# A change to a kernel

A Trainium2 kernel in Tile. Each change is traced through the code before it is run; then its result is given, and at the end why.

## The reference

~~~python
import jax, jax.numpy as jnp
from jax import lax
import numpy as np
D_MODEL = 1024
BATCH = 1
SEQ = 1024
DEPTH = 1
CHUNK = 64
Q_BLOCK = 128
A_HEADS = 8
A_HEAD_DIM = D_MODEL // 16
A_WIDTH = A_HEADS * A_HEAD_DIM
POOL_WINDOWS = (2, 4, 8, 16)
POOL_GROUPS = len(POOL_WINDOWS)
POOL_WIDTH = D_MODEL // 4
POOL_GROUP_DIM = POOL_WIDTH // POOL_GROUPS
CONV_WIDTH = D_MODEL // 4
CONV_K = 3
N_BRANCH = 3
MIX_WIDTH = A_WIDTH + POOL_WIDTH + CONV_WIDTH
D_FF = 4 * D_MODEL
RMS_EPS = 1e-6
NEG_INF = -1e30
IN_COLS = 3 * A_WIDTH + A_HEADS + POOL_WIDTH + 3 * CONV_WIDTH + N_BRANCH * D_MODEL
kernel_name = 'hybrid_fox_pool_conv_block'
def rmsnorm(x, g):
    xf = x.astype(jnp.float32)
    y = xf * lax.rsqrt(jnp.mean(xf * xf, axis=-1, keepdims=True) + RMS_EPS)
    return (y * g.astype(jnp.float32)).astype(x.dtype)
def forgetting_attention(q, k, v, f_logit):
    b, s, h, dh = q.shape
    q = q.transpose(0, 2, 1, 3)
    k = k.transpose(0, 2, 1, 3)
    v = v.transpose(0, 2, 1, 3)
    log_f = jax.nn.log_sigmoid(f_logit.astype(jnp.float32))
    cum_f = jnp.cumsum(log_f, axis=1).transpose(0, 2, 1)
    scale = dh ** -0.5
    outs = []
    for i in range(s // Q_BLOCK):
        qs, qe = i * Q_BLOCK, (i + 1) * Q_BLOCK
        qb = q[:, :, qs:qe]
        kb = k[:, :, :qe]
        vb = v[:, :, :qe]
        logits = jnp.einsum('bhqd,bhkd->bhqk', qb, kb).astype(jnp.float32) * scale
        logits = logits + cum_f[:, :, qs:qe, None] - cum_f[:, :, None, :qe]
        causal = jnp.arange(qs, qe)[:, None] >= jnp.arange(qe)[None, :]
        logits = jnp.where(causal[None, None], logits, NEG_INF)
        p = jax.nn.softmax(logits, axis=-1).astype(v.dtype)
        outs.append(jnp.einsum('bhqk,bhkd->bhqd', p, vb))
    o = jnp.concatenate(outs, axis=2)
    return o.transpose(0, 2, 1, 3).reshape(b, s, h * dh)
def pool_mixer(u, w_pool, pool_scale):
    b, s, _ = u.shape
    uf = u.astype(jnp.float32)
    cs = jnp.cumsum(uf, axis=1)
    groups = []
    for g, w in enumerate(POOL_WINDOWS):
        sl = slice(g * POOL_GROUP_DIM, (g + 1) * POOL_GROUP_DIM)
        cs_g = cs[..., sl]
        lagged = jnp.pad(cs_g, ((0, 0), (w, 0), (0, 0)))[:, :s]
        count = jnp.minimum(jnp.arange(1, s + 1, dtype=jnp.float32), float(w))
        groups.append((cs_g - lagged) / count[None, :, None] - uf[..., sl])
    p = jnp.stack(groups, axis=2).astype(u.dtype)
    y = jnp.einsum('bsgc,gcd->bsgd', p, w_pool).reshape(b, s, POOL_WIDTH)
    return y * pool_scale
def short_conv(h, b_gate, c_gate, conv_w):
    u = c_gate * h
    y = lax.conv_general_dilated(
        u, conv_w[:, None, :].astype(u.dtype), window_strides=(1,), padding=[(CONV_K - 1, 0)],
        dimension_numbers=('NWC', 'WIO', 'NWC'), feature_group_count=CONV_WIDTH)
    return b_gate * y
def hybrid_layer(x, c, w_ada, b_ada, g_mix_pre, g_mix_post, g_ff_pre, g_ff_post, w_in, b_f,
                 w_pool, pool_scale, conv_w, w_branch, w_out, w_ff1, w_ff2):
    b, s, d = x.shape
    mod = jax.nn.silu(c) @ w_ada + b_ada
    shift_m, scale_m, gate_m, shift_f, scale_f, gate_f = jnp.split(mod, 6, axis=-1)
    h = rmsnorm(x, g_mix_pre) * (1.0 + scale_m[:, None]) + shift_m[:, None]
    z = h @ w_in
    sizes = [A_WIDTH, A_WIDTH, A_WIDTH, A_HEADS, POOL_WIDTH, CONV_WIDTH, CONV_WIDTH, CONV_WIDTH]
    cuts = [int(v) for v in np.cumsum(sizes)]
    q, k, v, fl, pu, ch, cb, cc, gl = jnp.split(z, cuts, axis=-1)
    heads = (b, s, A_HEADS, A_HEAD_DIM)
    br_a = forgetting_attention(q.reshape(heads), k.reshape(heads), v.reshape(heads), fl + b_f)
    br_b = pool_mixer(pu, w_pool, pool_scale)
    br_c = short_conv(ch, cb, cc, conv_w)
    gates = jax.nn.sigmoid(gl).reshape(b, s, N_BRANCH, d)
    wa = w_branch[:A_WIDTH]
    wb = w_branch[A_WIDTH:A_WIDTH + POOL_WIDTH]
    wc = w_branch[A_WIDTH + POOL_WIDTH:]
    merged = gates[:, :, 0] * (br_a @ wa) + gates[:, :, 1] * (br_b @ wb) + gates[:, :, 2] * (br_c @ wc)
    y = merged @ w_out
    x = x + gate_m[:, None] * rmsnorm(y, g_mix_post)
    h2 = rmsnorm(x, g_ff_pre) * (1.0 + scale_f[:, None]) + shift_f[:, None]
    y2 = jnp.square(jax.nn.relu(h2 @ w_ff1)) @ w_ff2
    return x + gate_f[:, None] * rmsnorm(y2, g_ff_post)
def setup_inputs(seed: int = 0) -> dict:
    key = jax.random.key(seed)
    ks = jax.random.split(key, 20)
    def nrm(k, shape, std):
        return jax.random.normal(k, shape, jnp.float32) * std
    d = D_MODEL
    branch_row_scale = jnp.concatenate([
        jnp.full((A_WIDTH,), A_WIDTH ** -0.5, jnp.float32),
        jnp.full((POOL_WIDTH,), POOL_WIDTH ** -0.5, jnp.float32),
        jnp.full((CONV_WIDTH,), CONV_WIDTH ** -0.5, jnp.float32)])
    return {
        'x': nrm(ks[0], (BATCH, SEQ, d), 1.0),
        'c': nrm(ks[1], (BATCH, d), 1.0),
        'w_ada': nrm(ks[2], (DEPTH, d, 6 * d), 0.5 * d ** -0.5),
        'b_ada': nrm(ks[3], (DEPTH, 6 * d), 0.02),
        'g_mix_pre': 1.0 + nrm(ks[4], (DEPTH, d), 0.05),
        'g_mix_post': 1.0 + nrm(ks[5], (DEPTH, d), 0.05),
        'g_ff_pre': 1.0 + nrm(ks[6], (DEPTH, d), 0.05),
        'g_ff_post': 1.0 + nrm(ks[7], (DEPTH, d), 0.05),
        'w_in': nrm(ks[8], (DEPTH, d, IN_COLS), d ** -0.5),
        'b_f': 3.0 + nrm(ks[9], (DEPTH, A_HEADS), 0.1),
        'w_pool': nrm(ks[10], (DEPTH, POOL_GROUPS, POOL_GROUP_DIM, POOL_GROUP_DIM), POOL_GROUP_DIM ** -0.5),
        'pool_scale': 1.0 + nrm(ks[11], (DEPTH, POOL_WIDTH), 0.1),
        'conv_w': nrm(ks[12], (DEPTH, CONV_K, CONV_WIDTH), CONV_K ** -0.5),
        'w_branch': nrm(ks[13], (DEPTH, MIX_WIDTH, d), 1.0) * branch_row_scale[None, :, None],
        'w_out': nrm(ks[14], (DEPTH, d, d), d ** -0.5),
        'w_ff1': nrm(ks[15], (DEPTH, d, D_FF), d ** -0.5),
        'w_ff2': nrm(ks[16], (DEPTH, D_FF, d), D_FF ** -0.5),
    }
def reference(x, c, w_ada, b_ada, g_mix_pre, g_mix_post, g_ff_pre, g_ff_post, w_in, b_f,
              w_pool, pool_scale, conv_w, w_branch, w_out, w_ff1, w_ff2):
    for l in range(DEPTH):
        x = hybrid_layer(x, c, w_ada[l], b_ada[l], g_mix_pre[l], g_mix_post[l], g_ff_pre[l], g_ff_post[l],
                         w_in[l], b_f[l], w_pool[l], pool_scale[l], conv_w[l], w_branch[l], w_out[l],
                         w_ff1[l], w_ff2[l])
    return x
_drawn_inputs = setup_inputs
def setup_inputs(seed=0):
    import zlib
    import numpy as np
    out = dict(_drawn_inputs(seed))
    spreads = {}
    factors = {'g_mix_post': 3.491,
     'g_ff_pre': 3.494,
     'g_ff_post': 4.117,
     'b_f': 64.0,
     'pool_scale': 3.445}
    for name, (base, spread) in spreads.items():
        noise = np.random.default_rng([zlib.crc32(name.encode()), seed]).standard_normal(out[name].shape)
        drawn = base * np.exp(spread * noise) if base else spread * noise
        out[name] = __import__('jax').numpy.asarray(drawn.astype(out[name].dtype))
    for name, factor in factors.items():
        out[name] = (out[name] * factor).astype(out[name].dtype)
    return out
~~~

## The kernel

This version passes the check below.

~~~python
from contextlib import ExitStack
import concourse.bass as bass
import concourse.tile as tile
from concourse import mybir
from concourse.masks import make_identity
from concourse._compat import with_exitstack
F32 = mybir.dt.float32
F32R = mybir.dt.float32r
BF16 = mybir.dt.bfloat16
AF = mybir.ActivationFunctionType
ALU = mybir.AluOpType
P = 128
S = 1024
D = 1024
KT = D // P
NT = S // P
NH = 8
DH = 64
HALF = 512
DFF = 4096
NF = DFF // P
EPS = 1e-6
NEG = -1e30
VA = 4 * DH + NH
VB = 4 * DH
CHS = (2,) * 14 + (4,)
XE = "GGAAGAVA"
PLAN = {
    0: "h1", 5: "q1 k1", 14: "p0 q2 b1 m0", 22: "p1 q3 m1",
}
ORDER = (0, 2, 3, 1)
DEPTH = 2
ATT = "GGGM"
POOL_SPLIT_END = 20
C_BADA, C_GMPRE, C_GMPOST, C_GFPRE, C_GFPOST, C_PS, C_CW = 0, 48, 56, 64, 72, 80, 82
N_COLS = 88
@with_exitstack
def kernel_body(
    ctx: ExitStack,
    tc: tile.TileContext,
    x: bass.AP,
    c: bass.AP,
    w_ada: bass.AP,
    cols: bass.AP,
    b_f: bass.AP,
    w_in: bass.AP,
    w_va: bass.AP,
    w_vb: bass.AP,
    w_pool: bass.AP,
    w_branch: bass.AP,
    w_out: bass.AP,
    w_ff1: bass.AP,
    w_ff2: bass.AP,
    out: bass.AP,
):
    nc = tc.nc
    V, A, G, T = nc.vector, nc.scalar, nc.gpsimd, nc.tensor
    const = ctx.enter_context(tc.tile_pool(name="const", bufs=1))
    small = ctx.enter_context(tc.tile_pool(name="small", bufs=4))
    big = ctx.enter_context(tc.tile_pool(name="big", bufs=1))
    psum = ctx.enter_context(tc.tile_pool(name="psum", bufs=1, space=bass.MemoryType.PSUM))
    dram = ctx.enter_context(tc.tile_pool(name="dram", bufs=1, space=bass.MemoryType.DRAM))
    BUFS = {"H": 16, "B": 16, "M": 8, "raw": 2, "whi": 2, "wlo": 2, "G": 4}
    PBUFS = {"mm": 3, "s": 2, "pt": 1, "pu": 1, "av": 1}
    two = [False, 0]
    uid = [0]
    def sb(tag, dtype=F32, shape=(P, 1024), name=None):
        uid[0] += 1
        return big.tile(list(shape), dtype, tag=tag, name=f"{name or tag}_{uid[0]}", bufs=BUFS[tag])
    def ps(tag, shape=(P, HALF)):
        if tag == "pt" and two[0]:
            two[1] ^= 1
            tag = ("pt", "pu")[two[1]]
        uid[0] += 1
        return psum.tile(list(shape), F32, tag=tag, name=f"ps_{tag}_{uid[0]}", bufs=PBUFS[tag])
    def f32(ap):
        return ap.bitcast(F32)
    def split(hi, lo, src):
        A.activation(hi, src, AF.Copy)
        V.tensor_tensor(out=lo, in0=src, in1=f32(hi), op=ALU.subtract)
    def pool_split(hi, lo, src):
        G.tensor_scalar(hi, src, 1.0, 0.0, op0=ALU.mult, op1=ALU.add)
        G.tensor_tensor(out=lo, in0=src, in1=f32(hi), op=ALU.subtract)
    def mixed_split(hi, lo, src):
        G.tensor_scalar(hi, src, 1.0, 0.0, op0=ALU.mult, op1=ALU.add)
        with tc.high_priority():
            V.tensor_tensor(out=lo, in0=src, in1=f32(hi), op=ALU.subtract)
    def early_split(hi, lo, src):
        with tc.high_priority():
            A.activation(hi, src, AF.Copy)
        G.tensor_tensor(out=lo, in0=src, in1=f32(hi), op=ALU.subtract)
    def load_w(src, parts=split, tag=None, rtag=None):
        raw = sb(rtag or tag or "raw", name="wr")
        nc.sync.dma_start(raw, src)
        hi = sb(tag or "whi", F32R, name="whi")
        lo = sb(tag or "wlo", F32R, name="wlo")
        parts(hi, lo, raw)
        return hi, lo
    ccol = const.tile([P, KT], F32, name="ccol")
    nc.sync.dma_start(ccol, c)
    x_t = [None] * NT
    def load_x(t):
        x_t[t] = sb("B", name="x")
        nc.sync.dma_start(x_t[t], x[t])
    for t in range(4):
        load_x(t)
    colt = const.tile([P, N_COLS], F32, name="colt")
    nc.sync.dma_start(colt, cols)
    bfb = const.tile([P, NH], F32, name="bfb")
    nc.sync.dma_start(bfb, b_f.broadcast_to([P, NH]))
    zero = const.tile([P, 1], F32, name="zero")
    V.memset(zero, 0.0)
    epst = const.tile([P, 1], F32, name="epst")
    V.memset(epst, 0.25 * EPS)
    misc = sb("B", name="misc")
    ones = misc[:, 0:P]
    V.memset(ones, 1.0)
    ident = const.tile([P, P], F32, name="ident")
    make_identity(nc, ident)
    tri = misc[:, P:2 * P]
    G.memset(tri, 1.0)
    G.affine_select(out=tri, in_=tri, compare_op=ALU.is_ge, fill=0.0, base=0,
                    pattern=[[1, P]], channel_multiplier=-1)
    identb = const.tile([P, P], BF16, name="identb")
    G.tensor_copy(identb, ident)
    maskb = const.tile([P, P], BF16, name="maskb")
    G.memset(maskb, 0.0)
    G.affine_select(out=maskb, in_=maskb, compare_op=ALU.is_ge, fill=NEG, base=0,
                    pattern=[[-1, P]], channel_multiplier=1)
    modc = const.tile([P, 48], F32, name="modc")
    am = const.tile([P, 8], F32, name="am")
    af = const.tile([P, 8], F32, name="af")
    inv = const.tile([P, 2, 16], F32, name="inv")
    for i in range(16):
        G.memset(inv[:, :, i:i + 1], float(i + 1))
    for g in range(4):
        r0 = (g % 2) * 64
        sl = inv[r0:r0 + 64, g // 2, :]
        G.tensor_scalar(sl, sl, float(2 << g), None, op0=ALU.min)
    V.reciprocal(inv, inv)
    sc = const.tile([P, KT], F32, name="sc")
    ec = const.tile([P, KT], F32, name="ec")
    A.activation(ec, ccol, AF.Exp, scale=-1.0)
    sq_i = A.activation(am, ec, AF.Sqrt)
    V.tensor_scalar(sc, ec, 1.0, None, op0=ALU.add)
    V.reciprocal(sc, sc)
    V.tensor_tensor(out=sc, in0=sc, in1=ccol, op=ALU.mult)
    cb = sb("G", name="cb")
    for n in range(2):
        pcb = ps("pt")
        for i in range(4):
            k = 4 * n + i
            T.matmul(pcb[:, i * P:(i + 1) * P], sc[:, k:k + 1].broadcast_to([P, P]), ident, start=True, stop=True)
        cb_i = V.tensor_copy(cb[:, n * HALF:(n + 1) * HALF], pcb)
    wpb = const.tile([P, 2, P], F32, name="wpb")
    G.memset(wpb, 0.0)
    br_d = dram.tile([KT, P, S], F32, name="br_d")
    x2_d = dram.tile([NT, P, D], F32, name="x2_d")
    nck_d = dram.tile([NH, S], F32, name="nck_d")
    gr_d = dram.tile([2, D], F32, name="gr_d")
    cb_d = dram.tile([1, D], F32, name="cb_d")
    cbs = [cb]
    def ada(i, tag):
        w = sb(tag, name="wa")
        nc.sync.dma_start(w, w_ada[i])
        V.tensor_tensor_reduce(out=w, in0=w, in1=cbs[0], scale=1.0, scalar=colt[:, C_BADA + i:C_BADA + i + 1],
                               op0=ALU.mult, op1=ALU.add, accum_out=modc[:, i:i + 1])
    def rstd(ssq, r):
        n = ssq.shape[-1]
        u, w, q = (small.tile([P, n], F32, tag=f"r{i}", name="ru") for i in range(3))
        A.activation(u, ssq, AF.Sqrt, bias=epst, scale=0.25 / D)
        V.tensor_scalar(w, ssq, 0.25 / D, 0.25 * EPS, op0=ALU.mult, op1=ALU.add)
        V.reciprocal(q, u)
        for i in range(n):
            cs = slice(i, i + 1)
            V.scalar_tensor_tensor(out=w[:, cs], in0=w[:, cs], scalar=q[:, cs], in1=u[:, cs],
                                   op0=ALU.mult, op1=ALU.add)
        return V.reciprocal(r, w)
    ssq = const.tile([P, NT], F32, name="ssq")
    rs0 = const.tile([P, NT], F32, name="rs0")
    hT = [[sb("H", F32R, name=f"hT{k}{i}") for i in range(2)] for k in range(KT)]
    wvA = [None] * 4
    wvB = [None] * 4
    fl = const.tile([P, NT, NH], F32, name="fl")
    vS = [None] * NT
    def norm_half(hf):
        sq = sb("B" if hf else "raw", name="sq")
        for t in range(4 * hf, 4 * hf + 4):
            with tc.issue_after(sq_i.ins):
                A.activation(sq, x_t[t], AF.Square, accum_out=ssq[:, t:t + 1])
        after, last_a = cb_i, None
        for t0 in range(4 * hf, 4 * hf + 4, 2):
            with tc.issue_after(after.ins):
                r_i = rstd(ssq[:, t0:t0 + 2], rs0[:, t0:t0 + 2])
            if hf == 0:
                after = r_i
            for t in (t0, t0 + 1):
                r, xt = rs0[:, t:t + 1], x_t[t]
                if XE[t] == "V":
                    i = V.tensor_scalar(xt, xt, r, None, op0=ALU.mult)
                    after = i if hf == 0 else after
                elif XE[t] == "A":
                    last_a = A.activation(xt, xt, AF.Copy, scale=r)
                else:
                    G.tensor_scalar(xt, xt, r, 0.0, op0=ALU.mult, op1=ALU.add)
        return after, last_a
    def hT_half(hf, k):
        p = ps("pt")
        for i in range(4):
            T.transpose(p[:, i * P:(i + 1) * P], x_t[4 * hf + i][:, k * P:(k + 1) * P], ident)
        h = sb("G", name="h32", shape=(P, HALF))
        A.activation(h, p, AF.Identity, bias=modc[:, k:k + 1], scale=am[:, k:k + 1])
        cs = slice(hf * HALF, (hf + 1) * HALF)
        A.activation(hT[k][0][:, cs], h, AF.Copy)
        V.tensor_tensor(out=hT[k][1][:, cs], in0=h, in1=f32(hT[k][0][:, cs]), op=ALU.subtract)
    def v_chain(t, part, tag):
        n = VA if part == 0 else VB
        p = ps(tag)
        tk = slice(t * P, (t + 1) * P)
        for k in range(KT):
            w = (wvA, wvB)[part][k // 2]
            wh, wl = w[:, k % 2, 0, :], w[:, k % 2, 1, :]
            hh, hl = hT[k][0][:, tk], hT[k][1][:, tk]
            T.matmul(p[:, :n], hh, wh, start=(k == 0), stop=False)
            T.matmul(p[:, :n], hh, wl, start=False, stop=False)
            T.matmul(p[:, :n], hl, wh, start=False, stop=(k == KT - 1))
        if part == 0:
            vS[t] = sb("B", F32R, (P, NH, 2, DH), name="vS")
            V.tensor_tensor(out=fl[:, t, :], in0=p[:, VB:VA], in1=bfb, op=ALU.add)
        hs = slice(4 * part, 4 * part + 4)
        pv = p[:, 0:VB].rearrange("p (h d) -> p h d", h=4)
        A.activation(vS[t][:, hs, 0, :], pv, AF.Copy)
        V.tensor_tensor(out=vS[t][:, hs, 1, :], in0=pv, in1=f32(vS[t][:, hs, 0, :]), op=ALU.subtract)
    xv_i, xa_i = norm_half(0)
    uw = [None] * 3
    U_LOADS = {0: (0, 11, pool_split, None), 2: (1, 10, early_split, None), 4: (2, 12, early_split, "B")}
    for k in range(KT):
        with tc.issue_after(xv_i.ins):
            ada(8 + k, "B")
            ada(k, "B")
        V.scalar_tensor_tensor(out=am[:, k:k + 1], in0=modc[:, 8 + k:9 + k], scalar=1.0,
                               in1=colt[:, C_GMPRE + k:C_GMPRE + k + 1], op0=ALU.add, op1=ALU.mult)
        if k % 2 == 0:
            wvA[k // 2] = sb("M", F32R, (P, 2, 2, VA), name="wva")
        raw = sb("raw", name="wvr", shape=(P, VA))
        nc.sync.dma_start(raw, w_va[k])
        pool_split(wvA[k // 2][:, k % 2, 0, :], wvA[k // 2][:, k % 2, 1, :], raw)
        hT_half(0, k)
        if k in U_LOADS:
            with tc.issue_after(xa_i.ins):
                i, m, parts, tag = U_LOADS[k]
                uw[i] = load_w(w_in[m], parts, tag, "B")
    def load_wvb(k2):
        raw = sb("raw", name="wvr", shape=(P, 2, VB))
        nc.sync.dma_start(raw, w_vb[k2])
        wvB[k2] = sb("M", F32R, (P, 2, 2, VB), name="wvb")
        (split if k2 % 2 else pool_split)(wvB[k2][:, :, 0, :], wvB[k2][:, :, 1, :], raw)
    for i in (0, 2):
        load_x(4 + i)
        load_x(5 + i)
        load_wvb(i)
        load_wvb(i + 1)
    nc.sync.dma_start(cb_d, cb[0:1, :])
    for g in range(4):
        r0 = (g % 2) * 64
        nc.sync.dma_start(wpb[r0:r0 + 64, g // 2, r0:r0 + 64], w_pool[g])
    def gemm_T(wts, rhs, ks, hf, tag):
        p = ps(tag)
        cs = slice(hf * HALF, (hf + 1) * HALF)
        wh, wl = wts
        n = len(ks)
        for i, (kw, kr) in enumerate(ks):
            a, b = wh[:, kw * P:(kw + 1) * P], wl[:, kw * P:(kw + 1) * P]
            r0, r1 = rhs[kr][0][:, cs], rhs[kr][1][:, cs]
            T.matmul(p, a, r0, start=(i == 0), stop=False)
            T.matmul(p, a, r1, start=False, stop=False)
            T.matmul(p, b, r0, start=False, stop=(i == n - 1))
        return p
    K8 = [(k, k) for k in range(KT)]
    def conv_taps(m, u, y, hf):
        cw = [colt[:, C_CW + 3 * m + j:C_CW + 3 * m + j + 1] for j in range(3)]
        a, b = hf * HALF, (hf + 1) * HALF
        V.tensor_scalar(y[:, a:b], u[:, a:b], cw[2], None, op0=ALU.mult)
        for d in (1, 2):
            lo = max(a, d)
            V.scalar_tensor_tensor(out=y[:, lo:b], in0=u[:, lo - d:b - d], scalar=cw[2 - d], in1=y[:, lo:b],
                                   op0=ALU.mult, op1=ALU.add)
    def conv0_half(hf):
        cs = slice(hf * HALF, (hf + 1) * HALF)
        A.activation(cu0[:, cs], gemm_T(uw[1], hT, K8, hf, "s"), AF.Copy)
        V.tensor_tensor(out=cu0[:, cs], in0=gemm_T(uw[0], hT, K8, hf, "av"), in1=cu0[:, cs], op=ALU.mult)
        pb = gemm_T(uw[2], hT, K8, hf, "pu")
        conv_taps(0, cu0, cy0, hf)
        V.tensor_tensor(out=cy0[:, cs], in0=pb, in1=cy0[:, cs], op=ALU.mult)
    for t, tag in zip(range(4), ("mm", "mm", "mm", "s")):
        v_chain(t, 0, tag)
    cu0 = sb("G", name="cu")
    cy0 = sb("B", name="cy")
    conv0_half(0)
    norm_half(1)
    for t, tag in zip(range(4), ("mm", "mm", "mm", "s")):
        if t == 3:
            two[0] = True
            hT_half(1, 0)
            hT_half(1, 1)
        v_chain(t, 1, tag)
    for k in range(2, KT):
        hT_half(1, k)
    for t, tag in zip(range(4, 8), ("mm", "mm", "mm", "s")):
        v_chain(t, 0, tag)
    conv0_half(1)
    nc.sync.dma_start(br_d[6], cy0)
    for t, tag in zip(range(4, 8), ("mm", "mm", "mm", "s")):
        v_chain(t, 1, tag)
    NFL = NT * NH
    flat = fl.rearrange("p t h -> p (t h)")
    e1, s1, s2, q1, lff, pre_f = (misc[:, 256 + i * NFL:256 + (i + 1) * NFL] for i in range(6))
    ncr = misc[:, 640:640 + P]
    V.tensor_scalar(s1, flat, -1.0, None, op0=ALU.mult)
    V.tensor_tensor(out=s1, in0=s1, in1=flat, op=ALU.min)
    A.activation(e1, s1, AF.Exp)
    V.tensor_scalar(s1, e1, 2.0, None, op0=ALU.add)
    V.reciprocal(s1, s1)
    V.tensor_tensor(out=s1, in0=s1, in1=e1, op=ALU.mult)
    V.tensor_tensor(out=s2, in0=s1, in1=s1, op=ALU.mult)
    V.tensor_scalar(q1, s2, 2.0 / 17, 2.0 / 15, op0=ALU.mult, op1=ALU.add)
    for d in (13, 11, 9, 7, 5, 3, 1):
        V.tensor_tensor(out=q1, in0=q1, in1=s2, op=ALU.mult)
        V.tensor_scalar(q1, q1, 2.0 / d, None, op0=ALU.add)
    V.tensor_tensor(out=q1, in0=q1, in1=s1, op=ALU.mult)
    lf = lff.rearrange("p (t h) -> p t h", h=NH)
    V.tensor_scalar(lff, flat, 0.0, None, op0=ALU.min)
    V.tensor_tensor(out=lff, in0=lff, in1=q1, op=ALU.subtract)
    pre = pre_f.rearrange("p (t h) -> p t h", h=NH)
    V.memset(pre[:, 0, :], 0.0)
    for t in range(1, NT):
        V.tensor_tensor(out=pre[:, t, :], in0=pre[:, t - 1, :], in1=lf[:, t - 1, :], op=ALU.add)
    pc = ps("av")
    T.matmul(pc[:, :NFL], tri, lff, start=True, stop=False)
    T.matmul(pc[:, :NFL], ones, pre_f, start=False, stop=True)
    cum = const.tile([P, NT, NH], F32, name="cum")
    V.tensor_copy(cum.rearrange("p t h -> p (t h)"), pc[:, :NFL])
    pr = ps("pt")
    T.transpose(pr[:NFL, :P], cum.rearrange("p t h -> p (t h)"), ident)
    V.tensor_scalar(ncr[:NFL], pr[:NFL, :P], -1.0, None, op0=ALU.mult)
    nc.sync.dma_start(nck_d.rearrange("h (t k) -> t h k", k=P), ncr[:NFL, :])
    def proj(m, evac):
        wts = load_w(w_in[m], mixed_split if m < POOL_SPLIT_END else split)
        for hf in range(2):
            evac(gemm_T(wts, hT, K8, hf, "mm"), hf, slice(hf * HALF, (hf + 1) * HALF))
    A0, B0 = slice(0, 64), slice(64, 128)
    def qk_pair(p):
        QS = [sb("M", F32R, name="qs") for _ in range(2)]
        KH = [sb("M", F32R, name="kh") for _ in range(2)]
        KL = sb("M", F32R, name="kl")
        def ev_q(pp, hf, cs):
            for h, (own, oth) in enumerate(((A0, B0), (B0, A0))):
                A.activation(QS[h][own, cs], pp[own], AF.Copy, scale=0.125)
                V.scalar_tensor_tensor(out=QS[h][oth, cs], in0=pp[own], scalar=0.125,
                                       in1=f32(QS[h][own, cs]), op0=ALU.mult, op1=ALU.subtract)
        def ev_k(pp, hf, cs):
            for h, (own, oth) in enumerate(((A0, B0), (B0, A0))):
                A.activation(KH[h][own, cs], pp[own], AF.Copy)
                G.tensor_scalar(KH[h][oth, cs], f32(KH[h][own, cs]), 1.0, 0.0, op0=ALU.mult, op1=ALU.add)
                V.tensor_tensor(out=KL[own, cs], in0=pp[own], in1=f32(KH[h][own, cs]), op=ALU.subtract)
        proj(2 * p, ev_q)
        proj(2 * p + 1, ev_k)
        return QS, KH, KL
    br_sb = {}
    last_pe = [None]
    def att_scores(hd, cq, QS, KH, KL, nck):
        h = hd % 2
        own = (A0, B0)[h]
        Pt = []
        for i in (2 * cq, 2 * cq + 1):
            L = (i + 1) * P
            if cq < 2:
                if i % 2 == 0:
                    pk = sb("B", name="prob", shape=(P, 2, HALF))
                pr_ = pk[:, i % 2, :]
            else:
                pr_ = sb("B", name="prob")
            mn = small.tile([P, 1], F32, tag="mn", name="mn")
            qs = slice(i * P, (i + 1) * P)
            npc = (L + HALF - 1) // HALF
            for pc_ in range(npc):
                c0 = pc_ * HALF
                n = min(HALF, L - c0)
                nn = max(n, 256)
                s = ps("s")
                last = pc_ == npc - 1
                T.matmul(s[:, :nn], QS[h][:, qs], KH[h][:, c0:c0 + nn], start=True, stop=False)
                T.matmul(s[:, :nn], QS[h][own, qs], KL[own, c0:c0 + nn], start=False, stop=not last)
                if last:
                    T.matmul(s[:, n - P:n], identb, maskb, start=False, stop=True)
                V.tensor_tensor_reduce(out=pr_[:, c0:c0 + n], in0=s[:, :n], in1=nck[:, c0:c0 + n],
                                       scale=-1.0, scalar=(3e38 if pc_ == 0 else mn),
                                       op0=ALU.add, op1=ALU.min, accum_out=mn)
            cq_ = cum[:, i, hd:hd + 1]
            V.scalar_tensor_tensor(out=mn, in0=mn, scalar=cq_, in1=cq_, op0=ALU.subtract, op1=ALU.add)
            sm = small.tile([P, 1], F32, tag="sm", name="sm")
            A.activation(pr_[:, :L], pr_[:, :L], AF.Exp, bias=mn, scale=-1.0, accum_out=sm)
            V.reciprocal(sm, sm)
            G.tensor_scalar(pr_[:, :L], pr_[:, :L], sm, 0.0, op0=ALU.mult, op1=ALU.add)
            Pt.append(pr_)
        return Pt
    def att_values(hd, cq, Pt, att):
        own = (A0, B0)[hd % 2]
        av = ps("av")
        nj = 2 * cq + 2
        for j0 in range(0, nj, 2):
            diag = j0 == nj - 2
            pt = ps("pt")
            PT = sb("B", F32R, (P, 2, HALF), name="PT")
            o0 = P if diag else 0
            if diag:
                G.tensor_scalar(PT[:, :, 0:P], zero.unsqueeze(2).broadcast_to([P, 2, P]), 1.0, 0.0, op0=ALU.mult, op1=ALU.add)
            offs = [256 * (1 - jj if diag else jj) for jj in range(2)]
            for jj in range(2):
                for qq in range(2):
                    o = offs[jj] + qq * P
                    if o >= o0:
                        T.transpose(pt[:, o:o + P], Pt[qq][:, (j0 + jj) * P:(j0 + jj + 1) * P], ident)
            split(PT[:, 0, o0:], PT[:, 1, o0:], pt[:, o0:])
            for jj in range(2):
                j = j0 + jj
                st = vS[j][:, hd, :, :].rearrange("p a d -> p (a d)")
                for pp in range(2):
                    last_pe[0] = T.matmul(av[:, :256], st, PT[:, pp, offs[jj]:offs[jj] + 256],
                             start=(j == 0 and pp == 0), stop=(j == nj - 1 and pp == 1))
        tmp = small.tile([64, 256], F32, tag="t256", name="avt", bufs=2)
        A.activation(tmp, av[B0, :256], AF.Copy)
        V.tensor_tensor(out=att[own, cq * 256:(cq + 1) * 256], in0=av[A0, :256], in1=tmp, op=ALU.add)
    def load_nck(hd):
        nck = sb("B", name="nck")
        nc.sync.dma_start(nck, nck_d[hd:hd + 1, :].broadcast_to([P, S]))
        return nck
    def pool_unit(m):
        u, sA, sB = sb("G", name="pu"), sb("G", name="psa"), sb("B", name="psb")
        proj(8 + m, lambda pp, hf, cs: A.activation(u[:, cs], pp, AF.Copy))
        src, cur = u, sA
        sums = {}
        for g in range(2 * m + 2):
            w = 1 << g
            V.tensor_copy(cur[:, 0:w], src[:, 0:w])
            V.tensor_tensor(out=cur[:, w:], in0=src[:, w:], in1=src[:, :S - w], op=ALU.add)
            sums[g] = cur
            src, cur = cur, (sB if cur is sA else sA)
        pm = sums[2 * m]
        for r in range(2):
            g = 2 * m + r
            rows = slice(r * 64, r * 64 + 64)
            sm_, o_ = sums[g][rows], pm[rows]
            V.tensor_tensor(out=o_[:, 0:16], in0=sm_[:, 0:16], in1=inv[rows, m, :], op=ALU.mult)
            V.tensor_tensor(out=o_[:, 0:16], in0=o_[:, 0:16], in1=u[rows, 0:16], op=ALU.subtract)
            V.scalar_tensor_tensor(out=o_[:, 16:], in0=sm_[:, 16:], scalar=1.0 / (2 << g),
                                   in1=u[rows, 16:], op0=ALU.mult, op1=ALU.subtract)
        return m, pm, sums[2 * m + 1]
    def pool_map(m, pm, o):
        for hf in range(2):
            cs = slice(hf * HALF, (hf + 1) * HALF)
            pp = ps("mm")
            with tc.issue_after(last_pe[0].ins):
                T.matmul(pp, wpb[:, m, :], pm[:, cs], start=True, stop=True)
            A.activation(o[:, cs], pp, AF.Copy, scale=colt[:, C_PS + m:C_PS + m + 1])
        nc.sync.dma_start(br_d[4 + m], o)
    def conv_unit(m):
        u = sb("G", name="cu")
        y = sb("G", name="cy")
        def ev_h(pp, hf, cs):
            A.activation(u[:, cs], pp, AF.Copy)
        def ev_c(pp, hf, cs):
            V.tensor_tensor(out=u[:, cs], in0=pp, in1=u[:, cs], op=ALU.mult)
        def ev_b(pp, hf, cs):
            conv_taps(m, u, y, hf)
            V.tensor_tensor(out=y[:, cs], in0=pp, in1=y[:, cs], op=ALU.mult)
        last = lambda: (proj(12 + 3 * m, ev_b), nc.sync.dma_start(br_d[6 + m], y))
        return [lambda: proj(10 + 3 * m, ev_h), lambda: proj(11 + 3 * m, ev_c), last]
    def gate(j, b):
        sg_ = sb("G", name="sig")
        proj(16 + 3 * j + b, lambda pp, hf, cs: A.activation(sg_[:, cs], pp, AF.Sigmoid))
        return sg_
    ada_rest = list(range(16, 48))
    def more_ada(n):
        for _ in range(n):
            if ada_rest:
                ada(ada_rest.pop(0), "M")
    conv1, pools = [], []
    def conv1_unit(i):
        if not conv1:
            conv1.extend(conv_unit(1))
        conv1[i]()
    acts = {
        "p0": lambda: pools.append(pool_unit(0)),
        "p1": lambda: pools.append(pool_unit(1)),
        "h1": lambda: conv1_unit(0),
        "k1": lambda: conv1_unit(1),
        "b1": lambda: conv1_unit(2),
        "m0": lambda: pool_map(*pools.pop(0)),
        "m1": lambda: pool_map(*pools.pop(0)),
    }
    for p in (1, 2, 3):
        acts[f"q{p}"] = lambda p=p: qk.update({p: qk_pair(p)})
    qk = {0: qk_pair(0)}
    att, nck, pend = {}, {}, []
    def flush():
        hd, cq, Pt = pend.pop(0)
        p = hd // 2
        att_values(hd, cq, Pt, att[p])
        if hd % 2 == 1 and cq == ORDER[-1]:
            if p == 3:
                br_sb[p] = att[p]
            else:
                nc.sync.dma_start(br_d[p], att[p])
    for hd in range(NH):
        p = hd // 2
        if hd % 2 == 0:
            att[p] = sb(ATT[p], name="att")
        nck = load_nck(hd)
        for n, cq in enumerate(ORDER):
            Pt = att_scores(hd, cq, *qk[p], nck)
            pend.append((hd, cq, Pt))
            if len(pend) > DEPTH:
                flush()
            for a in PLAN.get(4 * hd + n, "").split():
                acts[a]()
    while pend:
        flush()
    def mod_rows():
        for k in range(KT):
            V.scalar_tensor_tensor(out=af[:, k:k + 1], in0=modc[:, 32 + k:33 + k], scalar=1.0,
                                   in1=colt[:, C_GFPRE + k:C_GFPRE + k + 1], op0=ALU.add, op1=ALU.mult)
        for i, (g0, c0) in enumerate(((16, C_GMPOST), (40, C_GFPOST))):
            gc = const.tile([P, 8], F32, name=f"gc{i}")
            V.tensor_tensor(out=gc, in0=modc[:, g0:g0 + 8], in1=colt[:, c0:c0 + 8], op=ALU.mult)
            pg = ps("pt")
            T.transpose(pg[:8, :P], gc, ident)
            gr = sb("G", shape=(8, P), name="gr")
            V.tensor_copy(gr, pg[:8, :P])
            nc.sync.dma_start(gr_d[i:i + 1, :].rearrange("o (j p) -> (o j) p", p=P), gr)
    br = [None] * KT
    def load_br(k):
        if k in br_sb:
            raw = br_sb[k]
        else:
            raw = sb("M", name="brr")
            nc.sync.dma_start(raw, br_d[k])
        hi, lo = sb("B", F32R, name="brh"), sb("B", F32R, name="brl")
        split(hi, lo, raw)
        br[k] = (hi, lo)
    cb2 = sb("M", name="cb2")
    nc.sync.dma_start(cb2, cb_d.broadcast_to([P, D]))
    cbs[0] = cb2
    mg = []
    KB = {0: [(k, k) for k in range(4)], 1: [(4, 4), (5, 5)], 2: [(6, 6), (7, 7)]}
    BT = {1: ("s", "s"), 2: ("pt", "pt"), 0: ("av", "s")}
    for j in range(KT):
        sig = {b: gate(j, b) for b in (1, 2, 0)}
        if j == 0:
            for k in (4, 5, 6, 7, 0, 1, 2, 3):
                load_br(k)
        wts = load_w(w_branch[j])
        m = sb("M", name="mg")
        tmp = sb("G", name="mt")
        for hf, b in [(h, b) for b in (1, 2, 0) for h in (0, 1)] if j == KT - 1 else [(h, b) for h in (0, 1) for b in (1, 2, 0)]:
            cs = slice(hf * HALF, (hf + 1) * HALF)
            pp = gemm_T(wts, br, KB[b], hf, BT[b][hf])
            o = m if b == 1 else tmp
            V.tensor_tensor(out=o[:, cs], in0=pp, in1=sig[b][:, cs], op=ALU.mult)
            if b != 1:
                V.tensor_tensor(out=m[:, cs], in0=m[:, cs], in1=tmp[:, cs], op=ALU.add)
        mg.append(m)
        if j < 4:
            more_ada(8)
        if j == 4:
            mod_rows()
    wo = []
    for k in range(KT):
        raw = sb("raw" if k < 2 else "B", name="wor")
        nc.sync.dma_start(raw, w_out[k])
        hi, lo = sb("H", F32R, name="woh"), sb("H", F32R, name="wol")
        split(hi, lo, raw)
        wo.append((hi, lo))
    gmb = sb("G", name="gmb")
    nc.sync.dma_start(gmb, gr_d[0:1, :].broadcast_to([P, D]))
    ssy = const.tile([P, NT, 2], F32, name="ssy")
    ssy1 = const.tile([P, NT], F32, name="ssy1")
    rsy = const.tile([P, NT], F32, name="rsy")
    ss2 = const.tile([P, NT], F32, name="ss2")
    rs2 = const.tile([P, NT], F32, name="rs2")
    h2T = [None] * KT
    def out_tile(t):
        tk = slice(t * P, (t + 1) * P)
        xt = sb("raw" if (t // 2) % 2 == 0 else "G", name="x2")
        nc.sync.dma_start(xt, x[t])
        mh = sb("whi", F32R, (P, KT, P), name="mh")
        ml = sb("wlo", F32R, (P, KT, P), name="ml")
        for k in range(KT):
            A.activation(mh[:, k, :], mg[k][:, tk], AF.Copy)
            V.tensor_tensor(out=ml[:, k, :], in0=mg[k][:, tk], in1=f32(mh[:, k, :]), op=ALU.subtract)
        pss = []
        yt = sb("G", name="yt")
        for n in range(2):
            p = ps("mm" if t % 2 == 0 else "s")
            ns = slice(n * HALF, (n + 1) * HALF)
            for k in range(KT):
                T.matmul(p, mh[:, k, :], wo[k][0][:, ns], start=(k == 0), stop=False)
                T.matmul(p, mh[:, k, :], wo[k][1][:, ns], start=False, stop=False)
                T.matmul(p, ml[:, k, :], wo[k][0][:, ns], start=False, stop=(k == KT - 1))
            A.activation(yt[:, ns], p, AF.Square, accum_out=ssy[:, t, n:n + 1])
            pss.append(p)
        V.tensor_tensor(out=ssy1[:, t:t + 1], in0=ssy[:, t, 0:1], in1=ssy[:, t, 1:2], op=ALU.add)
        rstd(ssy1[:, t:t + 1], rsy[:, t:t + 1])
        for n in range(2):
            ns = slice(n * HALF, (n + 1) * HALF)
            y = yt[:, ns]
            V.scalar_tensor_tensor(out=y, in0=pss[n], scalar=rsy[:, t:t + 1], in1=gmb[:, ns],
                                   op0=ALU.mult, op1=ALU.mult)
            V.tensor_tensor(out=xt[:, ns], in0=xt[:, ns], in1=y, op=ALU.add)
        nc.sync.dma_start(x2_d[t], xt)
        A.activation(yt, xt, AF.Square, accum_out=ss2[:, t:t + 1])
        rstd(ss2[:, t:t + 1], rs2[:, t:t + 1])
        V.tensor_scalar(xt, xt, rs2[:, t:t + 1], None, op0=ALU.mult)
        return xt
    def h2T_pair(tp, xs):
        for k0 in range(0, KT, 2):
            p = ps("pt")
            for kk in range(2):
                for i in range(2):
                    o = kk * 256 + i * P
                    T.transpose(p[:, o:o + P], xs[i][:, (k0 + kk) * P:(k0 + kk + 1) * P], ident)
            for kk in range(2):
                k = k0 + kk
                if h2T[k] is None:
                    h2T[k] = (sb("B", F32R, name="h2h"), sb("B", F32R, name="h2l"))
                cs = slice(tp * 256, (tp + 1) * 256)
                hi, lo = h2T[k][0][:, cs], h2T[k][1][:, cs]
                h = small.tile([P, 256], F32, tag="t256", name="h2t", bufs=2)
                A.activation(h, p[:, kk * 256:(kk + 1) * 256], AF.Identity,
                             bias=modc[:, 24 + k:25 + k], scale=af[:, k:k + 1])
                V.tensor_copy(hi, h)
                V.tensor_tensor(out=lo, in0=h, in1=f32(hi), op=ALU.subtract)
    pairs = []
    for tp in range(4):
        x0 = out_tile(2 * tp)
        if tp:
            h2T_pair(tp - 1, pairs[tp - 1])
        pairs.append((x0, out_tile(2 * tp + 1)))
    yacc = [None] * NT
    gfb = sb("G", name="gfb")
    nc.sync.dma_start(gfb, gr_d[1:2, :].broadcast_to([P, D]))
    ssf = const.tile([P, NT, 3], F32, name="ssf")
    rsf = const.tile([P, NT], F32, name="rsf")
    def ff1(f, wts, u, hf):
        cs = slice(hf * HALF, (hf + 1) * HALF)
        p = gemm_T(wts, h2T, K8, hf, "mm")
        r = sb("G", name="fr", shape=(P, HALF))
        A.activation(r, p, AF.Relu)
        V.tensor_tensor(out=r, in0=r, in1=r, op=ALU.mult)
        split(u[0][:, cs], u[1][:, cs], r)
    f0 = 0
    for ch, n_f in enumerate(CHS):
        fs = range(f0, f0 + n_f)
        f0 += n_f
        last = f0 == NF
        us, w2 = [], []
        if ch == 0:
            w1 = [load_w(w_ff1[f], split, "M") for f in fs[:2]]
            us = [(sb("H", F32R, name="uh"), sb("H", F32R, name="ul")) for f in fs[:2]]
            ff1(0, w1[0], us[0], 0)
            h2T_pair(3, pairs[3])
            ff1(1, w1[1], us[1], 0)
            ff1(0, w1[0], us[0], 1)
            ff1(1, w1[1], us[1], 1)
        for f in fs[len(us):]:
            w1f = load_w(w_ff1[f])
            us.append((sb("H", F32R, name="uh"), sb("H", F32R, name="ul")))
            for hf in range(2):
                ff1(f, w1f, us[-1], hf)
        for f in fs:
            raw = sb("raw", name="w2r")
            nc.sync.dma_start(raw, w_ff2[f])
            hi, lo = sb("H", F32R, name="w2h"), sb("H", F32R, name="w2l")
            split(hi, lo, raw)
            w2.append((hi, lo))
        for t in range(NT):
            tk = slice(t * P, (t + 1) * P)
            if ch == 0:
                yacc[t] = sb("M", name="yacc")
            tail = last and t == NT - 1
            if last:
                xt, sq, yl = sb("B", name="x2r"), sb("B", name="sq"), sb("B", name="yl")
                nc.sync.dma_start(xt, x2_d[t])
            for n, (a, b) in enumerate(((0, 512), (512, 768), (768, 1024)) if tail else ((0, 512), (512, 1024))):
                ns = slice(a, b)
                pf = ps(("s", "s", "av")[(2 * t + n) % 3])
                p = pf[:, :b - a]
                for i in range(n_f):
                    T.matmul(p, us[i][0][:, tk], w2[i][0][:, ns], start=(i == 0), stop=False)
                    T.matmul(p, us[i][0][:, tk], w2[i][1][:, ns], start=False, stop=False)
                    T.matmul(p, us[i][1][:, tk], w2[i][0][:, ns], start=False, stop=(i == n_f - 1))
                ya = yacc[t][:, ns]
                if ch == 0:
                    A.activation(ya, p, AF.Copy)
                else:
                    V.tensor_tensor(out=ya, in0=ya, in1=p, op=ALU.add)
                if last:
                    A.activation(sq[:, ns], ya, AF.Square, accum_out=ssf[:, t, n:n + 1])
                    E = V if tail and n == 2 else G
                    E.tensor_tensor(out=yl[:, ns], in0=ya, in1=gfb[:, ns], op=ALU.mult)
                    if n:
                        V.tensor_tensor(out=ssf[:, t, 0:1], in0=ssf[:, t, 0:1], in1=ssf[:, t, n:n + 1], op=ALU.add)
            if last:
                rstd(ssf[:, t, 0:1], rsf[:, t:t + 1])
                for n in range(2):
                    ns = slice(n * HALF, (n + 1) * HALF)
                    V.scalar_tensor_tensor(out=yl[:, ns], in0=yl[:, ns], scalar=rsf[:, t:t + 1], in1=xt[:, ns],
                                           op0=ALU.mult, op1=ALU.add)
                    nc.sync.dma_start(out[0, tk, ns], yl[:, ns])
_INS = ["x", "c", "w_ada", "cols", "b_f", "w_in", "w_va", "w_vb", "w_pool", "w_branch", "w_out", "w_ff1", "w_ff2"]
_OUTS = [((1, 1024, 1024), "float32")]
def _layout(np, inp):
    a = {k: np.asarray(v) for k, v in inp.items()}
    def colv(v, n):
        return v.reshape(n, P).T
    def mtile(w, c0):
        return w.reshape(-1, P, w.shape[-1])[:, :, c0:c0 + P].transpose(1, 0, 2).reshape(P, -1)
    w_in = a["w_in"][0]
    starts = []
    for p in range(4):
        starts += [p * P, 512 + p * P]
    starts += [1544, 1544 + P]
    for m in range(2):
        starts += [1800 + m * P, 2312 + m * P, 2056 + m * P]
    for j in range(KT):
        starts += [2568 + b * 1024 + j * P for b in (0, 1, 2)]
    wr = w_in.reshape(KT, P, -1)
    cols = [colv(a["b_ada"][0], 48), colv(a["g_mix_pre"][0], 8), colv(a["g_mix_post"][0], 8),
            colv(a["g_ff_pre"][0], 8), colv(a["g_ff_post"][0], 8), colv(a["pool_scale"][0], 2),
            a["conv_w"][0].reshape(3, 2, P).transpose(2, 1, 0).reshape(P, 6)]
    return {
        "x": a["x"].reshape(NT, P, D),
        "c": a["c"].reshape(KT, P).T,
        "w_ada": a["w_ada"][0].reshape(D, 48, P).transpose(1, 2, 0),
        "cols": np.concatenate(cols, axis=1),
        "b_f": a["b_f"],
        "w_in": np.stack([mtile(w_in, s) for s in starts]),
        "w_va": np.concatenate([wr[:, :, 1024:1280], wr[:, :, 1536:1544]], axis=2),
        "w_vb": wr[:, :, 1280:1536].reshape(4, 2, P, VB).transpose(0, 2, 1, 3),
        "w_pool": a["w_pool"][0],
        "w_branch": np.stack([mtile(a["w_branch"][0], j * P) for j in range(KT)]),
        "w_out": a["w_out"][0].reshape(KT, P, D),
        "w_ff1": np.stack([mtile(a["w_ff1"][0], f * P) for f in range(NF)]),
        "w_ff2": a["w_ff2"][0].reshape(NF, P, D),
    }
def kernel(**inputs):
    import numpy as _np
    import concourse.bacc as _bacc
    import concourse.tile as _tile
    from concourse import mybir as _mybir
    from concourse.bass_utils import run_bass_kernel_spmd as _run
    nc = _bacc.Bacc("TRN2", target_bir_lowering=False, num_devices=1)
    laid = _layout(_np, inputs)
    arrays, args = {}, []
    for name in _INS:
        a = _np.ascontiguousarray(laid[name])
        arrays[f"in_{name}_dram"] = a
        args.append(nc.dram_tensor(f"in_{name}_dram", a.shape, _mybir.dt.from_np(a.dtype), kind="ExternalInput").ap())
    for i, (shape, dtype) in enumerate(_OUTS):
        dt = _mybir.dt.from_np(_np.dtype(dtype))
        args.append(nc.dram_tensor(f"out_{i}_dram", shape, dt, kind="ExternalOutput").ap())
    with _tile.TileContext(nc) as tc:
        kernel_body(tc, *args)
    r = _run(nc, [arrays], core_ids=[0])
    return r.results[0]["out_0_dram"]
~~~

## The check

Each version is built for the chip and then run in the instruction-level simulator with its race detector on. The run must end, and the outputs must be finite and agree with the reference within bounds. A version can fail by a data race, a semaphore race, a deadlock, NaN or inf, wrong values, a read of memory that it has not written, or a refusal by the build. The simulator fills memory that was never written with NaN and refuses most reads of bytes that still belong to an earlier tile. Tile gives a tile its slot at its first write; tiles of one tag take their slots in the order in which the code first writes them, while other ready work may be reordered; a deadlock over slots is found when the kernel is built.

## Change 1, to the kernel above

~~~diff
--- before.py
+++ after.py
@@ -121,11 +121,9 @@
     G.memset(tri, 1.0)
     G.affine_select(out=tri, in_=tri, compare_op=ALU.is_ge, fill=0.0, base=0,
                     pattern=[[1, P]], channel_multiplier=-1)
-    identb = const.tile([P, P], BF16, name="identb")
-    G.tensor_copy(identb, ident)
     maskb = const.tile([P, P], BF16, name="maskb")
     G.memset(maskb, 0.0)
-    G.affine_select(out=maskb, in_=maskb, compare_op=ALU.is_ge, fill=NEG, base=0,
+    G.affine_select(out=maskb, in_=maskb, compare_op=ALU.is_ge, fill=-NEG, base=0,
                     pattern=[[-1, P]], channel_multiplier=1)
     modc = const.tile([P, 48], F32, name="modc")
     am = const.tile([P, 8], F32, name="am")
@@ -382,6 +380,8 @@
                 pr_ = sb("B", name="prob")
             mn = small.tile([P, 1], F32, tag="mn", name="mn")
             qs = slice(i * P, (i + 1) * P)
+            nckd = small.tile([P, P], F32, tag="nckd", name="nckd", bufs=1)
+            V.tensor_tensor(out=nckd, in0=nck[:, qs], in1=maskb, op=ALU.add)
             npc = (L + HALF - 1) // HALF
             for pc_ in range(npc):
                 c0 = pc_ * HALF
@@ -390,12 +390,15 @@
                 s = ps("s")
                 last = pc_ == npc - 1
                 T.matmul(s[:, :nn], QS[h][:, qs], KH[h][:, c0:c0 + nn], start=True, stop=False)
-                T.matmul(s[:, :nn], QS[h][own, qs], KL[own, c0:c0 + nn], start=False, stop=not last)
+                T.matmul(s[:, :nn], QS[h][own, qs], KL[own, c0:c0 + nn], start=False, stop=True)
+                parts = [(0, n, nck[:, c0:c0 + n])]
                 if last:
-                    T.matmul(s[:, n - P:n], identb, maskb, start=False, stop=True)
-                V.tensor_tensor_reduce(out=pr_[:, c0:c0 + n], in0=s[:, :n], in1=nck[:, c0:c0 + n],
-                                       scale=-1.0, scalar=(3e38 if pc_ == 0 else mn),
-                                       op0=ALU.add, op1=ALU.min, accum_out=mn)
+                    parts = [(0, n - P, nck[:, c0:c0 + n - P])] if n > P else []
+                    parts.append((n - P, n, nckd))
+                for a0, b0, ck in parts:
+                    V.tensor_tensor_reduce(out=pr_[:, c0 + a0:c0 + b0], in0=s[:, a0:b0], in1=ck,
+                                           scale=-1.0, scalar=(mn if c0 + a0 else 3e38),
+                                           op0=ALU.add, op1=ALU.min, accum_out=mn)
             cq_ = cum[:, i, hd:hd + 1]
             V.scalar_tensor_tensor(out=mn, in0=mn, scalar=cq_, in1=cq_, op0=ALU.subtract, op1=ALU.add)
             sm = small.tile([P, 1], F32, tag="sm", name="sm")
@@ -672,17 +675,20 @@
             ff1(1, w1[1], us[1], 0)
             ff1(0, w1[0], us[0], 1)
             ff1(1, w1[1], us[1], 1)
+        def load_w2(f):
+            raw = sb("raw", name="w2r")
+            nc.sync.dma_start(raw, w_ff2[f])
+            hi, lo = sb("H", F32R, name="w2h"), sb("H", F32R, name="w2l")
+            split(hi, lo, raw)
+            w2.append((hi, lo))
         for f in fs[len(us):]:
             w1f = load_w(w_ff1[f])
             us.append((sb("H", F32R, name="uh"), sb("H", F32R, name="ul")))
             for hf in range(2):
                 ff1(f, w1f, us[-1], hf)
-        for f in fs:
-            raw = sb("raw", name="w2r")
-            nc.sync.dma_start(raw, w_ff2[f])
-            hi, lo = sb("H", F32R, name="w2h"), sb("H", F32R, name="w2l")
-            split(hi, lo, raw)
-            w2.append((hi, lo))
+            load_w2(f)
+        for f in fs[len(w2):]:
+            load_w2(f)
         for t in range(NT):
             tk = slice(t * P, (t + 1) * P)
             if ch == 0:
~~~

### Trace

1. Hunks in diff order.
 - Constants: `identb` (bf16, 256 bytes per partition) is removed, and the `fill` of `maskb` goes from `NEG` to `-NEG`.
 - `att_scores`, first place: a new tile `nckd`, [P, P] F32, pool `small`, tag `nckd`, `bufs=1`, is written by a Vector add of `nck[:, qs]` and `maskb`.
 - `att_scores`, second place: the `identb`/`maskb` matmul into PSUM tag `s` is gone, and `stop=True` moves to the KL matmul. The reduction is split into `parts`, the diagonal block taking `nckd`.
 - Feed-forward: `load_w2` becomes a function called after each f, which alters the first-write order of tags `raw` and `H`.

2. Removed name. `identb` was read only by the removed matmul; the transposes use `ident`. Nothing still reads it. `maskb` is still written by `G.memset` and `G.affine_select`, both before any head.

3. Space. `big` holds 42 slots of 4096 bytes (H 16, B 16, raw 2, whi 2, wlo 2, G 4), 172032, and 8 M slots of 2·2·264·4 = 4224, 33792: 205824 together. `small` holds `t256` at 2·1024 and five tags of four slots; at 32 bytes each these are 640, giving 208512. The `const` tiles, rounded to 32 bytes, come to about 3936, giving 212448. The limit by the Trainium skill's SBUF page is about 208 KiB. The change adds 512 and takes 256: about 212704. It fits, with about 100 bytes left under this rounding.

4. Legality of the new add. `V.tensor_tensor(out=nckd, in0=nck[:, qs], in1=maskb, op=ALU.add)` has F32 and bf16 inputs in SBUF, both starting at partition 0, output F32 in SBUF. Vector converts each stream to fp32. `nck` is written in full by its DMA, and `qs` is at most 896:1024. The reductions take one input from PSUM (`s`) and one from SBUF, so the limit of one PSUM input holds.

5. The split, by hand.
 - i=0: L=128, n=128, nn=256. `n > P` is false, so parts = [(0, 128, nckd)] and the scalar is 3e38.
 - i=2: L=384, n=384. Parts are (0, 256, nck[:, 0:256]) with 3e38, then (256, 384, nckd) with `mn`.
 - i=4: L=640. Piece 0 is not last: (0, 512) with 3e38. Piece 1 has c0=512, n=128: (0, 128, nckd), and c0+a0 = 512 selects `mn`.
 - i=7: L=1024. Piece 1 has n=512: (0, 384, nck[:, 512:896]), then (384, 512, nckd), both with `mn`.
 Every column below L is written once, and `mn` is started before it is read. The widths of `nckd` and of `nck[:, i*P:(i+1)*P]` agree with the diagonal block.

6. PSUM group. The first matmul has `start=True`, the second now ends the group on every piece. Each piece takes its own `s` tile, and Tile orders the Vector reads after the matmuls. `stop` has no effect on the bits by the PSUM page. Closed.

7. `nckd` with one slot. The add for i+1 waits for the reductions of i, which are earlier on Vector, and none of those waits for the later add. No cycle.

8. Sign of the mask. Does +1e30 in `nckd` push masked keys out of the softmax? `ncr` is written as `pr * -1.0`, so `nck` is −cum_k, the sign with which the reference adds it to the logits. The reduction has `op0=ALU.add` and `scale=-1.0`. With the scale on the sum, the value is −(s − cum_k), the negated logit apart from cum_q. The following line, `in0=mn, scalar=cq_ ... subtract` and then `add`, forms −(s − cum_k) − cum_q, the negated full logit, before adding cum_q back. So the code reads consistently only if the scale applies to the sum.

9. Could the scale apply to `in0` alone? The values would then be −s − cum_k, with cum_k of the wrong sign against s. With `b_f` scaled by 64 to about 192, exp(−192) is zero in fp32 and cum is about 0, so the passing run alone would not expose that. The Trainium skill does not say where `scale` acts. The uses of `nck` and `cq_` in the code support the sum, so that reading is taken, with some doubt left.

10. The consequence for masked columns. The old mask was added inside `s` as −1e30, and −(s − 1e30) = +1e30, which the minimum ignores and `exp(-1e30 + mn)` turns into 0. Now `affine_select` keeps 0 where q − k >= 0 and fills +1e30 elsewhere. A masked entry becomes −(s + nck + 1e30) = −1e30. `op1=ALU.min` takes it as `mn` for every row with a masked key.

11. Follow row 0 of i=0. Columns 1 to 127 hold about −1e30, and s is lost to rounding, so they are equal. `mn` = −1e30; subtracting and adding cum_q leaves it. The activation gives exp(1e30 − 1e30) = 1 on the 127 future keys and exp(−s' − 1e30) = 0 on the allowed key. `sm` = 127, and the row averages the values of future tokens. Row 127 of each block has no masked key and stays right; the other 127 of every 128 rows are wrong. All is finite: the bf16 rounding of 1e30 is the same number in every entry, so the difference is 0, not inf minus inf.

12. Feed-forward order. In ch=0, `us` has two entries, so the first loop is empty and `fs[0:]` loads both. In a middle chunk the H order is u, u, w2, w2, then again: eight writes, with 16 slots. In the last chunk n_f=4 needs 16: the first eight take slots freed by the chunk before the previous one, the rest wait for the previous chunk's matmuls, which come earlier and need none of them. `raw` alternates w1 and w2, each released by its split. `fs[len(w2):]` is then empty. No cycle, and w2 keeps f order.

13. Weighing. Space, legality, split indices, PSUM group and slot order all close. The sign in steps 8 to 11 does not: under the reading the code supports, attention weights fall on future keys in nearly every row on every schedule. The forecast is finite wrong values; the remaining doubt is the placement of `scale`.

Verdict before the run: it gives wrong values (chance of passing: 14 in 100).

### Result

The version gave wrong values.

~~~text
output 0 (1, 1024, 1024): relative error 6.163e-02 (under 2e-2 is asked for); farthest at (0, 0, 238): 2.1699025630950928 for -5.438727378845215
~~~

## Trying a fix

Steps 8, 10 and 11 found it. The relative error of 6.163e-02 and the farthest element (0, 0, 238), 2.1699025630950928 for -5.438727378845215, fit row 0 averaging future keys. The changed `fill=-NEG` likely sets it off; `nckd` needs NEG, because `scale=-1.0` negates the sum.

~~~diff
--- before.py
+++ after.py
@@ -124,5 +124,5 @@
     maskb = const.tile([P, P], BF16, name="maskb")
     G.memset(maskb, 0.0)
-    G.affine_select(out=maskb, in_=maskb, compare_op=ALU.is_ge, fill=-NEG, base=0,
+    G.affine_select(out=maskb, in_=maskb, compare_op=ALU.is_ge, fill=NEG, base=0,
                     pattern=[[-1, P]], channel_multiplier=1)
     modc = const.tile([P, 48], F32, name="modc")
~~~

With `NEG` in `maskb`, a future key becomes -(s + nck - 1e30), about 1e30, so the minimum passes over it and `Exp` gives 0. Allowed keys get an added 0. The patch changes no tile, slot or instruction order, and space stays near 212704 of about 212800 bytes. The remaining risk is a second numerical fault hidden by the first, or `scale` acting on `in0` alone; the failing run speaks against the latter. Chance of passing: 95 in 100.

The patched version passed the check.

The passing run confirms that restoring `fill=NEG` cures the fault; the patched version was not run on a chip. No order is added. The change stays: `identb` and its matmul are gone, `nckd` carries the mask, and `load_w2` follows each f; only the flipped sign is given up. `maskb` has this one fill, so no other place needs mending. The run tests the hunks together and proves none of them alone.

## Why change 1 failed

The deciding rule is that the `scale` of `tensor_tensor_reduce` acts on the sum of `in0` and `in1`, before the minimum. It comes from the code's use of `nck` and `cq_`, and the two runs bear it out. Before the change, `NEG` entered `s` through the `identb` matmul, and the negation made it a large positive value that the minimum ignored. A chip following the same instruction meaning would be harmed too, since the fault is arithmetic; not run.

The trace in hindsight. Steps 8, 10 and 11 decided it, and they hold. The recount agrees: 127 masked keys in row 0, none in row 127; 205824 + 2048 + 640 + 3936 = 212448, then + 512 − 256 = 212704, which leaves about 100 of about 212800; 16 writes of tag `H` in the last chunk. The two runs settle the doubt of step 9: with the scale on `in0` alone, +1e30 would have masked and `NEG` would have failed, and the runs came out the other way round. The build also went through, as step 3 expected. Step 9 openly rested on a reading of the code.

To carry over. When an additive mask moves from one operand of a negated minimum reduction to another, evaluate one masked entry through the scale, the minimum and the exponential, and check that its weight ends at 0.
